# A change to a kernel

A Trainium2 kernel in Tile. Each change is traced through the code before it is run; then its result is given, and at the end why.

## The inputs

From the reference program:

~~~python
D_MODEL = 1024
BATCH = 1
SEQ = 256
DEPTH = 2
N_EVEN = (DEPTH + 1) // 2
N_ODD = DEPTH // 2
D_FF = 2816
EPS = 1e-6
ROPE_THETA = 500000.0
HEAD_DIM = 64
ROT_DIM = HEAD_DIM // 4
Q_BLOCK = 128
NEG = -1e30
BIG = 1e30
LRU_WIDTH = D_MODEL // 2
LRU_BLOCKS = 8
LRU_BLOCK_DIM = LRU_WIDTH // LRU_BLOCKS
CONV_WIDTH = 4
LRU_C = 8.0
MOBA_HEADS = (D_MODEL // 2) // HEAD_DIM
MOBA_WIDTH = MOBA_HEADS * HEAD_DIM
MOBA_BLOCK = 256
MOBA_TOPK = 3
IN0_WIDTH = 2 * LRU_WIDTH + 3 * MOBA_WIDTH
MIX0_WIDTH = LRU_WIDTH + MOBA_WIDTH
NSA_HEADS = D_MODEL // HEAD_DIM
NSA_KV_GROUPS = 2
NSA_HPG = NSA_HEADS // NSA_KV_GROUPS
CMP_LEN = 32
CMP_STRIDE = 16
SEL_BLOCK = 64
SEL_TOPK = 16
WINDOW = 512
CMP_HIDDEN = 128
NSA_QD = NSA_HEADS * HEAD_DIM
NSA_KVD = NSA_KV_GROUPS * HEAD_DIM
IN1_WIDTH = NSA_QD + 6 * NSA_KVD + 3 * NSA_HEADS
MIX1_WIDTH = NSA_QD
kernel_name = "hybrid_lru_moba_nsa_macaron_adaln"
_drawn_inputs = setup_inputs
def setup_inputs(seed: int = 0) -> dict:
    key = jax.random.key(seed)
    ks = jax.random.split(key, 24)
    f32 = jnp.float32
    D = D_MODEL
    def nrm(k, shape, s):
        return s * jax.random.normal(k, shape, f32)
    a8 = jax.random.uniform(ks[14], (N_EVEN, LRU_WIDTH), f32, 0.9, 0.999)
    sig = a8 ** (1.0 / LRU_C)
    return {
        "x": nrm(ks[0], (BATCH, SEQ, D), 1.0),
        "c": nrm(ks[1], (BATCH, D), 1.0),
        "mod_w": nrm(ks[2], (DEPTH, D, 9 * D), 0.5 * D ** -0.5),
        "mod_b": nrm(ks[3], (DEPTH, 9 * D), 0.02),
        "norm_g": 1.0 + nrm(ks[4], (DEPTH, 3, D), 0.05),
        "ffn_w1": nrm(ks[5], (DEPTH, 2, D, 2 * D_FF), D ** -0.5),
        "ffn_w2": nrm(ks[6], (DEPTH, 2, D_FF, D), D_FF ** -0.5),
        "mix0_in_w": nrm(ks[7], (N_EVEN, D, IN0_WIDTH), D ** -0.5),
        "lru_conv_w": nrm(ks[8], (N_EVEN, CONV_WIDTH, LRU_WIDTH), CONV_WIDTH ** -0.5),
        "lru_conv_b": nrm(ks[9], (N_EVEN, LRU_WIDTH), 0.02),
        "lru_wa": nrm(ks[10], (N_EVEN, LRU_BLOCKS, LRU_BLOCK_DIM, LRU_BLOCK_DIM), LRU_BLOCK_DIM ** -0.5),
        "lru_ba": nrm(ks[11], (N_EVEN, LRU_BLOCKS, LRU_BLOCK_DIM), 0.02),
        "lru_wx": nrm(ks[12], (N_EVEN, LRU_BLOCKS, LRU_BLOCK_DIM, LRU_BLOCK_DIM), LRU_BLOCK_DIM ** -0.5),
        "lru_bx": nrm(ks[13], (N_EVEN, LRU_BLOCKS, LRU_BLOCK_DIM), 0.02),
        "lru_lambda": jnp.log(sig) - jnp.log1p(-sig),
        "mix0_out_w": nrm(ks[15], (N_EVEN, MIX0_WIDTH, D), MIX0_WIDTH ** -0.5),
        "mix1_in_w": nrm(ks[16], (N_ODD, D, IN1_WIDTH), D ** -0.5),
        "cmp_pos": nrm(ks[17], (N_ODD, 2, CMP_LEN, HEAD_DIM), 0.1),
        "cmp_w1": nrm(ks[18], (N_ODD, 2, CMP_LEN * HEAD_DIM, CMP_HIDDEN), (CMP_LEN * HEAD_DIM) ** -0.5),
        "cmp_w2": nrm(ks[19], (N_ODD, 2, CMP_HIDDEN, HEAD_DIM), CMP_HIDDEN ** -0.5),
        "mix1_out_w": nrm(ks[20], (N_ODD, MIX1_WIDTH, D), MIX1_WIDTH ** -0.5),
        "final_norm_g": 1.0 + nrm(ks[21], (D,), 0.05),
    }
def setup_inputs(seed=0):
    import zlib
    import numpy as np
    out = dict(_drawn_inputs(seed))
    spreads = {}
    factors = {'norm_g': 2.819, 'lru_conv_b': 4.719, 'lru_ba': 8.0, 'lru_bx': 8.0, 'cmp_pos': 7.337}
    for name, (base, spread) in spreads.items():
        noise = np.random.default_rng([zlib.crc32(name.encode()), seed]).standard_normal(out[name].shape)
        drawn = base * np.exp(spread * noise) if base else spread * noise
        out[name] = __import__('jax').numpy.asarray(drawn.astype(out[name].dtype))
    for name, factor in factors.items():
        out[name] = (out[name] * factor).astype(out[name].dtype)
    return out
~~~

## The kernel

This version passes the check below. Parts that the changes do not touch are left out, as marked.

~~~python
from contextlib import ExitStack
import numpy as np
import concourse.bass as bass
import concourse.tile as tile
from concourse import mybir
from concourse._compat import with_exitstack
F32 = mybir.dt.float32
F32R = mybir.dt.float32r
BF16 = mybir.dt.bfloat16
ACTF = mybir.ActivationFunctionType
ALU = mybir.AluOpType
AX = mybir.AxisListType
P = 128
D = 1024
KD = 8
S = 256
# ... lines 17 to 19 left out
RAW_BUFS = 7
SPL_BUFS = 8
CST = dict(ident=(0, 128), tri=(128, 256), rot=(384, 128), ropec=(512, 256), ropes=(768, 256),
           cmask=(1024, 32), valid=(1056, 2), vsel=(1058, 512))
# ... lines 24 to 27 left out
def ffn_order(head):
# ... lines 29 to 31 left out
    for j in range(head - 2):
        seq.append(("o", j))
# ... lines 34 to 36 left out
class Stream:
    def __init__(self, nc, pool, junk, cond, wst, mst, modraw, items, on_pool):
# ... lines 39 to 41 left out
        self.items = items
        self.dma_ptr = 0
        self.ptr = 0
        self.raw = {}
        self.split = {}
        self.n_split = 0
        self.n_free = 0
        self.done_m = set()
        self.pend = []
        self.age = 0
    def issue(self, n=1000):
        while n > 0 and self.dma_ptr < len(self.items) and self.dma_ptr - self.ptr < RAW_BUFS:
            kind, i = self.items[self.dma_ptr]
            t = self.pool.tile([P, 1024], F32, tag="raw", name="raw", bufs=RAW_BUFS)
            self.nc.sync.dma_start(out=t, in_=(self.wst if kind == "w" else self.mst)[i])
            self.raw[self.dma_ptr] = t
            self.dma_ptr += 1
            n -= 1
    def flush(self):
        while self.pend:
            i, raw = self.pend.pop(0)
            self.nc.scalar.activation(out=raw, in_=raw, func=ACTF.Copy,
                                      accum_out=self.modraw[i // 8][:, i % 8:i % 8 + 1])
            self.done_m.add(i)
    def step(self):
        nc = self.nc
        self.age += 1
        if self.age == 3:
            self.flush()
        if self.ptr >= len(self.items):
            return False
        kind, i = self.items[self.ptr]
        if kind == "w":
            if self.n_split - self.n_free >= SPL_BUFS:
                return False
            raw = self.raw.pop(self.ptr)
            h = self.pool.tile([P, 1024], F32R, tag="wh", name="wh", bufs=SPL_BUFS)
            l = self.pool.tile([P, 1024], F32R, tag="wl", name="wl", bufs=SPL_BUFS)
            nc.scalar.activation(out=h, in_=raw, func=ACTF.Copy)
            eng = nc.gpsimd if i in self.on_pool else nc.vector
            eng.tensor_tensor(out=l, in0=raw, in1=h.bitcast(F32), op=ALU.subtract)
            self.split[i] = (h, l)
            self.n_split += 1
        elif kind == "p":
            raw = self.raw.pop(self.ptr)
            nc.gpsimd.tensor_tensor(out=raw, in0=raw, in1=self.cond, op=ALU.mult)
            self.pend.append((i, raw))
            self.age = 0
        else:
            raw = self.raw.pop(self.ptr)
            nc.vector.scalar_tensor_tensor(
                out=self.junk, in0=raw, scalar=1.0, in1=self.cond, op0=ALU.mult, op1=ALU.mult,
                accum_out=self.modraw[i // 8][:, i % 8:i % 8 + 1])
            self.done_m.add(i)
        self.ptr += 1
        self.issue()
        return True
    def bg(self, n=1000):
        while n > 0 and self.step():
            n -= 1
    def fill(self, ahead):
        while self.n_split - self.n_free < ahead and self.step():
            pass
    def need(self, i):
        while i not in self.split:
            assert self.step(), "stream blocked"
        return self.split[i]
    def need_m(self, i):
        while i not in self.done_m:
            if any(i == p for p, _ in self.pend):
                self.flush()
            else:
                assert self.step(), "stream blocked"
    def free(self, i):
        assert i == self.n_free
        del self.split[i]
        self.n_free += 1
@with_exitstack
def hybrid_trunk_kernel(ctx: ExitStack, tc: tile.TileContext, xT, c, wst, mst, prm_d, cst_d, wab_d, cw1_d, cw2_d,
                        outT, n0, n1):
    nc = tc.nc
    V, A, PE, G = nc.vector, nc.scalar, nc.tensor, nc.gpsimd
# ... lines 124 to 133 stand in the diff
        return accp.tile([P, 512], F32, tag="ob", name="ob")
    def mm(out, lhsT, rhs, start, stop=False):
        PE.matmul(out, lhsT, rhs, start=start, stop=stop, skip_group_check=True)
    def mm3(out, a, b, start, stop=False):
        mm(out, a[0], b[0], start)
        mm(out, a[0], b[1], False)
        mm(out, a[1], b[0], False, stop)
    def split(h, l, src):
        A.activation(out=h, in_=src, func=ACTF.Copy)
        V.tensor_tensor(out=l, in0=src, in1=h.bitcast(F32), op=ALU.subtract)
    def at(w, k):
        return w[0][:, k * P:(k + 1) * P], w[1][:, k * P:(k + 1) * P]
    ctx.enter_context(tc.manual_schedule())
    cond = const.tile([P, D], F32, name="cond")
# ... lines 148 to 150 left out
    x = const.tile([P, KD, S], F32, name="x")
    cst = const.tile([P, NCST], F32, name="cst")
    def C(name):
        o, n = CST[name]
        return cst[:, o:o + n]
# ... lines 156 to 158 left out
    junk = const.tile([P, D], BF16, name="junk")
    modraw = [const.tile([P, 8], F32, name=f"modraw{i}") for i in range(18)]
    modv = [const.tile([P, 8], F32, name=f"modv{i}") for i in range(18)]
    HH = const.tile([P, KD, S + 2], F32R, name="HH")
    HL = const.tile([P, KD, S + 2], F32R, name="HL")
# ... lines 164 to 171 left out
    def hk(k, w=S):
        return HH[:, k, 0:w], HL[:, k, 0:w]
    def preload(func):
        A.activation(out=dummy, in_=epst, func=func)
    nf0, nf = len(ffn_order(4)), len(ffn_order(2))
    base = {}
    off = 0
    for name, n in (("f00", nf0), ("m0", n0), ("f01", nf), ("f10", nf), ("m1", n1), ("f11", nf)):
        base[name] = off
        off += n
    def weave(w0, nw, ms, lead, pool_every=0):
        out, mi = [], 0
        for q in range(nw):
            out.append(("w", w0 + q))
            want = 0 if q < lead else -(-len(ms) * (q + 1 - lead) // (nw - lead - 8))
            while mi < min(want, len(ms)):
# ... lines 188 to 204 stand in the diff
        on_pool |= set([base[name] + 6, base[name] + 7] + list(range(base[name] + 10, base[name] + n - 8, 3)))
    st = Stream(nc, wp, junk, cond, wst, mst, modraw, items, on_pool)
    st.issue(2)
    nc.sync.dma_start(out=x, in_=xT)
    nc.sync.dma_start(out=cst[:, 0:P], in_=cst_d[:, 0:P])
    st.issue()
    nc.sync.dma_start(out=cst[:, P:NCST], in_=cst_d[:, P:NCST])
    ident = C("ident")
    tri = C("tri")
# ... lines 214 to 216 left out
    def softplus():
        lam = PR("lam")
        al, y, z, z2, po, mx = [sp_t[:, i] for i in range(6)]
        V.tensor_scalar(out=mx, in0=lam, scalar1=-1.0, scalar2=0.0, op0=ALU.mult, op1=ALU.max)
        V.scalar_tensor_tensor(out=al, in0=lam, scalar=-1.0, in1=lam, op0=ALU.mult, op1=ALU.min)
        A.activation(out=y, in_=al, func=ACTF.Exp)
        V.tensor_scalar(out=z, in0=y, scalar1=2.0, scalar2=None, op0=ALU.add)
        V.reciprocal(out=z, in_=z)
        V.tensor_tensor(out=z, in0=z, in1=y, op=ALU.mult)
        V.tensor_tensor(out=z2, in0=z, in1=z, op=ALU.mult)
        V.tensor_scalar(out=po, in0=z2, scalar1=1.0 / 19.0, scalar2=1.0 / 17.0, op0=ALU.mult, op1=ALU.add)
        for n in (15, 13, 11, 9, 7, 5, 3, 1):
            V.tensor_tensor(out=po, in0=po, in1=z2, op=ALU.mult)
            V.tensor_scalar(out=po, in0=po, scalar1=1.0 / n, scalar2=None, op0=ALU.add)
        V.tensor_tensor(out=po, in0=po, in1=z, op=ALU.mult)
        V.scalar_tensor_tensor(out=po, in0=po, scalar=2.0, in1=mx, op0=ALU.mult, op1=ALU.add)
        V.tensor_scalar(out=sp8, in0=po, scalar1=8.0, scalar2=None, op0=ALU.mult)
        V.tensor_scalar(out=nsp8, in0=po, scalar1=-8.0, scalar2=None, op0=ALU.mult)
    softplus()
    made = set()
    def mod_chunk(n):
        if n not in made:
            made.add(n)
            st.need_m(8 * n + 7)
            V.tensor_tensor(out=modv[n], in0=modraw[n], in1=PR("mb")[:, 8 * n:8 * n + 8], op=ALU.add)
        return modv[n]
    def gain(l, i, k0=0, k1=KD):
# ... lines 244 to 246 left out
    def params(l, i):
        if (l, i) not in cache:
            a = const.tile([P, 8], F32, name=f"amp{l}{i}")
            V.scalar_tensor_tensor(out=a, in0=mod_chunk(9 * l + 3 * i + 1), scalar=1.0, in1=gain(l, i),
                                   op0=ALU.add, op1=ALU.mult)
# ... lines 252 to 262 left out
    class Stats:
        def __init__(self):
            self.s = tmp.tile([P, 2 * S], F32, tag="sqs", name="sqs", bufs=1)
            self.sq = []
        def add(self, b):
            sq = tmp.tile([P, 2 * S], F32, tag="sq", name="sq", bufs=3)
            A.activation(out=sq, in_=x[:, 2 * b:2 * b + 2].rearrange("p k t -> p (k t)"), func=ACTF.Square)
            self.sq.append(sq)
            if b == 1 or b == 2:
                G.tensor_tensor(out=self.s, in0=self.sq[0] if b == 1 else self.s, in1=sq, op=ALU.add)
        def sums(self):
            self.bank = ob()
            parts = [f[:, o:o + S] for f in (self.s, self.sq[3]) for o in (0, S)]
            for n, f in enumerate(parts):
                for t in range(2):
                    mm(self.bank[:, t:t + 1], f[:, t * P:(t + 1) * P], ones[:, 0:1], n == 0 and t == 0, n == 3)
            rt = tmp.tile([P, 2], F32, tag="rt", name="rt")
            A.activation(out=rt, in_=self.bank[:, 0:2], func=ACTF.Sqrt, scale=1.0 / D, bias=epst)
            rs = tmp.tile([P, 2], F32, tag="rs", name="rs")
            V.reciprocal(out=rs, in_=rt)
            self.dg = tmp.tile([P, S], F32, tag="dg", name="dg", bufs=1)
# ... lines 284 to 286 left out
        def bcast(self):
            mm(self.bank[:, S:2 * S], ones, self.dg, False, True)
            rbs = tmp.tile([P, S], F32, tag="rbs", name="rbs", bufs=1)
            A.activation(out=rbs, in_=self.bank[:, S:2 * S], func=ACTF.Copy)
            return rbs
    def update(d, accs, gate):
# ... lines 293 to 299 stand in the diff
        banks = []
        ws = []
        def group(k):
            for q in range(4):
                mm3(banks[q][:, 0:S + 2], at(ws[q], k), hk(k, S + 2), k == 0, k == KD - 1)
# ... lines 305 to 307 left out
        for b in range(4):
            steps[b]()
            for d in (2 * b, 2 * b + 1):
                update(d, accs, gate)
                A.activation(out=HH[:, d, 0:S], in_=x[:, d], func=ACTF.Identity, scale=amp[:, d:d + 1])
# ... lines 313 to 320 stand in the diff
        for _ in range(4):
            banks.append(ps())
        for k in range(4):
            group(k)
# ... lines 325 to 330 left out
        for i in pieces:
            st.free(i)
        return banks, rbs
    def make_h(ks, rbs, amp, shift, between=None, fills=()):
        ts = {}
        def low(k):
            V.scalar_tensor_tensor(out=HL[:, k, 0:S], in0=ts.pop(k), scalar=shift[:, k:k + 1],
                                   in1=HH[:, k, 0:S].bitcast(F32), op0=ALU.add, op1=ALU.subtract)
        for k in ks:
            t = ts[k] = tmp.tile([P, S], F32, tag="t", name="t", bufs=3)
# ... lines 341 to 344 left out
            if k in fills:
                st.bg(1)
        if between is not None:
            between()
        low(ks[-1])
    def ffn(name, l, i, prev):
        p0 = base[name]
        head = 4 if prev is None else 2
        idx = {key: p0 + q for q, key in enumerate(ffn_order(head))}
        fp = tc.tile_pool(name=f"ffn{name}", bufs=4)
        pool = fp.__enter__() if prev is None else None
        accs = [None] * 4
        gs = {}
        def finish(j, sa, in1):
            g = pool.tile([P, S], F32, tag="g", name="g", bufs=2)
# ... lines 360 to 381 left out
        if prev is None:
# ... lines 383 to 394 left out
            for k in range(KD):
# ... lines 396 to 403 left out
                more = range(ready_q, min(8, 2 * k + 2))
# ... lines 405 to 423 left out
        else:
# ... lines 425 to 429 left out
            for j in range(2):
                ba, bb = banks[2 * j], banks[2 * j + 1]
                ta = pool.tile([P, S], F32, tag="ta", name="ta", bufs=2)
                tb = pool.tile([P, S], F32, tag="tb", name="tb", bufs=2)
                sab = pool.tile([P, 2], F32, tag="sab", name="sab", bufs=2)
# ... lines 435 to 438 left out
                s = pool.tile([P, S], F32, tag="s", name="s", bufs=2)
                A.activation(out=s, in_=ta, func=ACTF.Silu, bias=sab[:, 0:1])
                finish(j, s, lambda g, s: V.scalar_tensor_tensor(out=g, in0=tb, scalar=sab[:, 1:2], in1=s,
                                                                 op0=ALU.add, op1=ALU.mult))
        for j in range(head, NFF):
            if prev is not None and j == head:
                bank = ob()
                for k in range(KD):
                    for half in range(2):
                        w1(j, half, k, bank)
                for h in "ab":
                    st.free(idx[h, j])
            else:
                bank = ps()
                for half in range(2):
                    for k in range(KD):
                        w1(j, half, k, bank)
                    st.free(idx["ab"[half], j])
            evac(j, bank)
            o_all(j - 2)
            if j < NFF - 1:
                st.bg()
            elif name != "f11":
                st.need(base[name] + len(idx) + 5)
            if j == NFF - 3:
                gate = gate_of(l, i)
                if (l, i) != (1, 2):
                    params(l + i // 2, (i + 1) % 3)
        o_all(NFF - 2)
        def step(b):
            o_tile(NFF - 1, 2 * b)
            o_tile(NFF - 1, 2 * b + 1)
# ... lines 471 to 477 stand in the diff
        def scores(t):
            jb = jobs[t]
            s = ps()
            q, k = jb["q"], jb["k"]
            mm(s[:, 0:P], q[:, 0:P], k[:, 0:P], True, True)
            mm(s[:, P:3 * P], q[:, P:2 * P], k[:, 0:2 * P], False, True)
            nm = ap.tile([P, 2], F32, tag="nm", name="nm", bufs=3)
            p = ap.tile([P, 3 * P], F32, tag="p", name="p", bufs=4)
            for o, w, c in ((0, P, 0), (P, 2 * P, 1)):
                V.tensor_tensor_reduce(p[:, o:o + w], s[:, o:o + w], tri[:, 2 * P - w:2 * P], -1.0, 3.0e38,
                                       ALU.add, ALU.min, nm[:, c:c + 1])
            sm = ap.tile([P, 2], F32, tag="sm", name="sm", bufs=3)
# ... lines 490 to 495 left out
        def norm(t):
            nm, p, sm = state[t]
            V.reciprocal(out=sm, in_=sm)
            if jobs[t]["gate"] is not None:
                V.tensor_tensor(out=sm, in0=sm, in1=jobs[t]["gate"], op=ALU.mult)
# ... lines 501 to 503 left out
        def trans(t):
            nm, p, sm = state.pop(t)
            pt = ps()
            for b in range(3):
                PE.transpose(pt[:, b * P:(b + 1) * P], p[:, b * P:(b + 1) * P], ident)
            th = ap.tile([P, 3 * P], F32, tag="pt", name="pt", bufs=3)
            A.activation(out=th, in_=pt[:, 0:3 * P], func=ACTF.Copy)
            state[t] = th
        def pv(t):
            th = state.pop(t)
            jb = jobs[t]
            y = jb["y"]()
            mm(y[:, 0:S], jb["v"](0), th[:, 0:2 * P], jb["first"])
            mm(y[:, P:S], jb["v"](1), th[:, 2 * P:3 * P], False, jb["last"])
# ... lines 518 to 531 left out
    def rope(z, ap):
        rp = ob()
        mm(rp[:, 0:S], C("rot"), z, True, True)
        t1 = ap.tile([P, S], F32, tag="rp1", name="rp1", bufs=2)
        t2 = ap.tile([P, S], F32, tag="rp2", name="rp2", bufs=2)
        V.tensor_tensor(out=t1, in0=z, in1=C("ropec"), op=ALU.mult)
        V.tensor_tensor(out=t2, in0=rp[:, 0:S], in1=C("ropes"), op=ALU.mult)
        V.tensor_tensor(out=t1, in0=t1, in1=t2, op=ALU.add)
        return t1
    def proj(idx, out, between=()):
        w = st.need(idx)
        for k in range(KD):
            mm3(out, at(w, k), hk(k), k == 0, k == KD - 1)
            if k < len(between):
                between[k]()
        st.free(idx)
    def proj2(i0, i1, o0, o1):
        w = [st.need(i0), st.need(i1)]
        for k in range(KD):
            for o, wq in zip((o0, o1), w):
                mm3(o, at(wq, k), hk(k), k == 0, k == KD - 1)
        st.free(i0)
        st.free(i1)
    class OutProj:
        def __init__(self, p0, pool):
            self.p0 = p0
            self.yh = pool.tile([P, KD, S], F32R, name="yh", bufs=1)
# ... lines 559 to 592 stand in the diff
        qb, rbs = transition(prev, amp, shift, [p0 + q for q in range(4)])
        make_h(range(KD), rbs, amp, shift, fills=(1, 3))
        mp_ = tc.tile_pool(name="m0", bufs=1)
        mp = mp_.__enter__()
        op = OutProj(p0 + 20, mp)
# ... lines 598 to 600 left out
        with tc.tile_pool(name="lru", bufs=1) as lp:
# ... lines 602 to 611 left out
            def drain(budget):
                while side and budget > 0:
                    cost, f = side.pop(0)
# ... lines 615 to 629 left out
            def q_done(t):
                V.tensor_scalar(out=qf[0][:, t], in0=aa[:, t], scalar1=sb[:, t:t + 1], scalar2=0.125, op0=ALU.add,
# ... lines 632 to 684 left out
            side.append((0, lambda: preload(ACTF.Gelu_apprx_tanh)))
            vb = [ps(), ps()]
            for q in range(4):
                wh, wl = st.need(p0 + 12 + q)
                for kk in range(2):
                    k = 2 * q + kk
                    sl = slice(kk * 512, kk * 512 + 512)
                    for t in range(2):
                        ts = slice(t * P, (t + 1) * P)
                        mm(vb[t], HH[:, k, ts], wh[:, sl], k == 0)
                        mm(vb[t], HH[:, k, ts], wl[:, sl], False)
                        mm(vb[t], HL[:, k, ts], wh[:, sl], False, k == KD - 1)
                st.free(p0 + 12 + q)
                st.fill(6)
# ... lines 699 to 707 left out
            for t in range(4):
                b = oa()
                proj(p0 + 16 + t, b[:, 0:S])
                A.activation(out=th[:, t], in_=b[:, 0:S], func=ACTF.Gelu_apprx_tanh)
                V.tensor_tensor(out=aa[:, t], in0=rg[:, t], in1=th[:, t], op=ALU.mult)
                st.fill(6)
            preload(ACTF.Exp)
            for t in range(0, 4, 2):
                split(op.yh[:, t:t + 2], op.yl[:, t:t + 2], aa[:, t:t + 2])
        ap_ = tc.tile_pool(name="att0", bufs=2)
        ap = ap_.__enter__()
        jobs = []
        cur = {}
        for hd in range(8):
            i, e = hd // 2, hd % 2
# ... lines 723 to 729 stand in the diff
                split(op.yh[:, 4 + i], op.yl[:, 4 + i], b[:, 0:S])
                op.ready(4 + i)
            jobs.append(dict(q=qf[0][rows, i], k=qf[1][rows, i],
                             v=lambda kt, i=i, e=e: vp[:, kt, i, 64 * e:64 * e + P],
                             y=ytile, first=e == 0, last=e == 1, gate=None, done=done if e == 1 else None))
# ... lines 735 to 747 stand in the diff
            op.step(b)
# ... lines 749 to 755 stand in the diff
        banks, rbs = transition(prev, amp, shift, [p0 + q for q in range(4)])
        make_h(range(KD), rbs, amp, shift, fills=(1, 3))
        mp_ = tc.tile_pool(name="m1", bufs=1)
        mp = mp_.__enter__()
# ... lines 760 to 763 left out
        gts = mp.tile([P, 2, 48], F32, name="gts")
        kbd = mp.tile([P, 32], F32, name="kbd")
        G.memset(kbd, 0.0)
        vb4 = mp.tile([P, 4, P], F32, name="vb4")
        pc = [mp.tile([P, 2 * P], F32, name=f"pc{w}") for w in range(2)]
        cw2 = mp.tile([P, 2, P], F32, name="cw2")
        zk = mp.tile([P, S], F32, name="zk")
        zq = [mp.tile([P, S], F32, name=f"zq{w}") for w in range(2)]
        hid = [mp.tile([P, 2, 16], F32, name=f"hid{w}") for w in range(2)]
        for w in range(2):
# ... lines 774 to 785 stand in the diff
            m = cp.tile([P, 4, S], F32, name="m")
            sb = cp.tile([P, 4], F32, name="sb")
            kc = cp.tile([P, 2, S], F32, name="kc")
            b0, b1 = oa(), oa()
            proj2(p0 + 4, p0 + 5, b0[:, 0:S], b1[:, 0:S])
            for q in range(4):
                V.tensor_tensor(out=m[:, q], in0=banks[q][:, 0:S], in1=rbs, op=ALU.mult)
                V.tensor_copy(out=sb[:, q:q + 1], in_=banks[q][:, S:S + 1])
                A.activation(out=kc[:, q] if q < 2 else kf[:, q - 2], in_=m[:, q], func=ACTF.Identity,
                             bias=sb[:, q:q + 1])
            xx = []
            for w in range(2):
                t = cp.tile([P, 2, S], F32, name=f"xx{w}")
                for half in range(2):
                    for g in range(2):
                        nc.sync.dma_start(out=t[64 * half:64 * half + 64, g], in_=kc[64 * g:64 * g + 64, w])
                xx.append(t)
# ... lines 803 to 806 left out
            do_q(0, b0[:, 0:S])
            do_q(1, b1[:, 0:S])
            vb = [ps(), ps()]
            for q in range(3):
                wh, wl = st.need(p0 + 6 + q)
                for k in range(3 * q, min(3 * q + 3, KD)):
                    sl = slice((k - 3 * q) * 304, (k - 3 * q) * 304 + 304)
                    for t in range(2):
                        ts = slice(t * P, (t + 1) * P)
                        o = vb[t][:, 0:304]
                        mm(o, HH[:, k, ts], wh[:, sl], k == 0)
                        mm(o, HH[:, k, ts], wl[:, sl], False)
                        mm(o, HL[:, k, ts], wh[:, sl], False, k == KD - 1)
                st.free(p0 + 6 + q)
                st.fill(6)
            for t in range(2):
                A.activation(out=gts[:, t], in_=vb[t][:, 256:304], func=ACTF.Sigmoid)
# ... lines 824 to 828 left out
            for w in range(2):
                t = cp.tile([P, 16, 2, 15], F32, name=f"x2{w}")
                pos = PR("pos")[:, 16 * w:16 * w + 16]
                for half in range(2):
                    rows = slice(64 * half, 64 * half + 64)
                    a = xx[w][rows]
                    for g in range(2):
                        src = bass.AP(tensor=a.tensor, offset=a.offset + g * S + half,
                                      ap=[list(a.ap[0]), [2, 16], [16, 15]])
# ... lines 838 to 846 stand in the diff
                for n in (2 * q, 2 * q + 1):
# ... lines 848 to 855 stand in the diff
        ap_ = tc.tile_pool(name="att1", bufs=2)
        ap = ap_.__enter__()
        def unrope_q(w):
            zr = rope(zq[w], ap)
            for i in range(4):
                for e in range(2):
                    r = 16 * (2 * i + e)
                    nc.sync.dma_start(out=qf[w][64 * e:64 * e + 16, i], in_=zr[r:r + 16])
        scb = {}
# ... lines 865 to 871 stand in the diff
        def cmp_soft(w):
            sc = ap.tile([P, 2, 8, 16], F32, tag="sc", name="sc", bufs=2)
            sc16 = sc.rearrange("p t h c -> p (t h) c")
            cm = C("cmask").rearrange("p (t c) -> p t c", t=2)
            V.tensor_tensor(out=sc, in0=scb[w][:, 0:2 * P].rearrange("p (t h c) -> p t h c", t=2, h=8),
                            in1=cm.unsqueeze(2).to_broadcast([P, 2, 8, 16]), op=ALU.add)
            nmx = ap.tile([P, 16], F32, tag="cnm", name="cnm", bufs=2)
            V.tensor_reduce(out=nmx, in_=sc16, axis=AX.X, op=ALU.max)
            V.tensor_tensor(out=sc16, in0=sc16, in1=nmx.unsqueeze(2).to_broadcast([P, 16, 16]), op=ALU.subtract)
            A.activation(out=sc, in_=sc, func=ACTF.Exp)
            sm = ap.tile([P, 16], F32, tag="csm", name="csm", bufs=2)
            V.tensor_reduce(out=sm, in_=sc16, axis=AX.X, op=ALU.add)
            V.reciprocal(out=sm, in_=sm)
            for t in range(2):
                v = sm[:, 8 * t:8 * t + 8].rearrange("p (i g) -> p i g", g=2)
                gt = gts[:, t].rearrange("p (g i c) -> p i g c", g=2, c=3)[:, 4 * w:4 * w + 4, :, 0]
                V.tensor_tensor(out=v, in0=v, in1=gt, op=ALU.mult)
            V.tensor_scalar(out=sm[:, 0:8], in0=sm[:, 0:8], scalar1=C("valid")[:, 0:1], scalar2=None, op0=ALU.mult)
            V.tensor_tensor(out=sc16, in0=sc16, in1=sm.unsqueeze(2).to_broadcast([P, 16, 16]), op=ALU.mult)
            return sc
        def cmp_trans(w, sc):
            pt = ps()
            scf = sc.rearrange("p t h c -> p (t h c)")
            for t in range(2):
# ... lines 896 to 903 stand in the diff
            rows, cols = slice(64 * g, 64 * g + 64), slice(16 * g, 16 * g + 16)
# ... lines 905 to 934 stand in the diff
        for i in range(8):
            for g in range(2):
                for br in range(2):
                    rows = slice(64 * g, 64 * g + 64)
# ... lines 939 to 965 stand in the diff
            op.step(b)
# ... lines 967 to 979 stand in the diff
        steps[b]()
        for d in (2 * b, 2 * b + 1):
            update(d, accs, gate)
        sts.add(b)
    sts.sums()
    rbs = sts.bcast()
    for k in range(KD):
        o = tmp.tile([P, S], F32, tag="t", name="t", bufs=3)
        V.scalar_tensor_tensor(out=o, in0=x[:, k], scalar=PR("fg")[:, k:k + 1], in1=rbs, op0=ALU.mult, op1=ALU.mult)
        nc.sync.dma_start(out=outT[k], in_=o)
def _cols(w):
    n = w.shape[1] // P
    return w.reshape(KD, P, n, P).transpose(2, 1, 0, 3).reshape(n, P, KD * P)
def _ffn_pieces(w1, w2, head):
    ab = _cols(w1)
    o = w2.reshape(NFF, P, D)
    pick = {"a": ab[:NFF], "b": ab[NFF:], "o": o}
    return [pick[kind][j] for kind, j in ffn_order(head)]
def _percol(v):
    return v.reshape(-1, P).T
def _constants():
    cst = np.zeros((P, NCST), np.float32)
    def put(name, a):
        o, n = CST[name]
        cst[:, o:o + n] = a.reshape(P, n)
# ... lines 1005 to 1027 left out
    put("vsel", vs)
    return cst
def _layout(i):
    f = {k: np.asarray(v) for k, v in i.items()}
    m0 = f["mix0_in_w"][0]
# ... lines 1033 to 1039 stand in the diff
    tok = np.concatenate([vs, vw, gl], axis=1).reshape(KD, P, 304)
    tp = np.zeros((3, P, 1024), np.float32)
    for n in range(3):
        t = tok[3 * n:3 * n + 3]
# ... lines 1044 to 1050 stand in the diff
    prm = np.zeros((P, NPRM), np.float32)
    def put(name, a):
        o, n = PRM[name]
        prm[:, o:o + n] = a.reshape(P, n)
    put("ng", _percol(f["norm_g"]))
    put("fg", _percol(f["final_norm_g"]))
    put("mb", _percol(f["mod_b"]))
    put("cw", f["lru_conv_w"][0].reshape(4, 4, P).transpose(2, 1, 0))
# ... lines 1059 to 1062 left out
    put("pos", f["cmp_pos"][0].reshape(2, 16, 2, 64).transpose(2, 3, 0, 1))
# ... lines 1064 to 1068 left out
    cw1 = f["cmp_w1"][0].reshape(2, 16, P, P).transpose(2, 0, 1, 3)
    cw2 = np.concatenate([f["cmp_w2"][0]] * 2, axis=2).transpose(1, 0, 2)
    arrays = dict(
        xT=f["x"][0].T.reshape(KD, P, S).transpose(1, 0, 2),
        c=f["c"].reshape(D),
        wst=np.stack(pieces),
        mst=f["mod_w"].transpose(0, 2, 1).reshape(2 * 72, P, D),
        prm=prm, cst=_constants(), wab=wab, cw1=cw1, cw2=cw2)
    return {k: np.ascontiguousarray(v) for k, v in arrays.items()}, len(p_m0), len(p_m1)
def kernel(**inputs):
    import concourse.bacc as _bacc
    from concourse.bass_utils import run_bass_kernel_spmd as _run
    arrays, n0, n1 = _layout(inputs)
    nc = _bacc.Bacc("TRN2", target_bir_lowering=False, num_devices=1)
    args = [nc.dram_tensor(k, a.shape, mybir.dt.from_np(a.dtype), kind="ExternalInput").ap()
            for k, a in arrays.items()]
    args.append(nc.dram_tensor("outT", (KD, P, S), F32, kind="ExternalOutput").ap())
    with tile.TileContext(nc) as tc:
        hybrid_trunk_kernel(tc, *args, n0, n1)
    r = _run(nc, [arrays], core_ids=[0])
    o = np.asarray(r.results[0]["outT"])
    return np.ascontiguousarray(o.reshape(D, S).T).reshape(1, S, D)
~~~

## The check

Each version is built for the chip and then run in the instruction-level simulator with its race detector on. The run must end, and the outputs must be finite and agree with the reference within bounds. A version can fail by a data race, a semaphore race, a deadlock, NaN or inf, wrong values, a read of memory that it has not written, or a refusal by the build. The simulator fills memory that was never written with NaN and refuses most reads of bytes that still belong to an earlier tile. Tile gives a tile its slot at its first write; tiles of one tag take their slots in the order in which the code first writes them, while other ready work may be reordered; a deadlock over slots is found when the kernel is built.

## Change 1, to the kernel above

~~~diff
--- before.py
+++ after.py
@@ -124,10 +124,20 @@
     const = ctx.enter_context(tc.tile_pool(name="const", bufs=1))
     wp = ctx.enter_context(tc.tile_pool(name="wp", bufs=1))
     tmp = ctx.enter_context(tc.tile_pool(name="tmp", bufs=2))
-    psp = ctx.enter_context(tc.tile_pool(name="psp", bufs=4, space=bass.MemoryType.PSUM))
     accp = ctx.enter_context(tc.tile_pool(name="accp", bufs=2, space=bass.MemoryType.PSUM))
+    banks4 = ExitStack()
+    ctx.callback(banks4.close)
+    psq = {}
+    def banks_for(name, n, n_y):
+        banks4.close()
+        psq["ps"] = banks4.enter_context(tc.tile_pool(name=name, bufs=n, space=bass.MemoryType.PSUM))
+        if n_y:
+            psq["y"] = banks4.enter_context(tc.tile_pool(name=name + "y", bufs=n_y, space=bass.MemoryType.PSUM))
+    banks_for("psp", 4, 0)
     def ps():
-        return psp.tile([P, 512], F32, tag="ps", name="ps")
+        return psq["ps"].tile([P, 512], F32, tag="ps", name="ps")
+    def ybank():
+        return psq["y"].tile([P, 512], F32, tag="y", name="y")
     def oa():
         return accp.tile([P, 512], F32, tag="oa", name="oa")
     def ob():
@@ -188,17 +198,24 @@
                 out.append(("p" if pool_every and mi % pool_every == 0 else "m", ms[mi]))
                 mi += 1
         return out
+    def spread(w0, ms, kinds):
+        out, n = [], len(ms)
+        for q in range(8):
+            out.append(("w", w0 + q))
+            out += [(kinds[i % len(kinds)], ms[i]) for i in range(n * q // 8, n * (q + 1) // 8)]
+        return out
     items = []
     for k in range(KD):
         items += [("m", 8 + k), ("m", k)]
         if k < 4:
             items += [("w", 2 * k), ("w", 2 * k + 1)]
     items += weave(8, nf0 - 8, list(range(16, 52)), 10, 4)
-    items += [("w", base["m0"] + q) for q in range(n0 - 2)] + [("p", i) for i in range(52, 64)]
-    items += [("w", base["m0"] + q) for q in range(n0 - 2, n0)]
+    items += [("w", base["m0"] + q) for q in range(n0 - 8)]
+    items += spread(base["m0"] + n0 - 8, range(52, 64), "p")
     items += weave(base["f01"], nf, list(range(64, 104)), 8)
-    items += weave(base["f10"], nf, list(range(104, 136)), 8)
-    items += [("w", base["m1"] + q) for q in range(n1)]
+    items += weave(base["f10"], nf, list(range(104, 112)), 8)
+    items += [("w", base["m1"] + q) for q in range(n1 - 8)]
+    items += spread(base["m1"] + n1 - 8, range(112, 136), "pm")
     items += weave(base["f11"], nf, list(range(136, 144)), 8)
     on_pool = set(range(8))
     for name, n in (("m0", n0), ("m1", n1)):
@@ -293,7 +310,7 @@
         V.scalar_tensor_tensor(out=x[:, d], in0=accs[d // 2][:, d % 2 * S:d % 2 * S + S], scalar=gate[:, d:d + 1],
                                in1=x[:, d], op0=ALU.mult, op1=ALU.add)
     def transition(prev, amp, shift, pieces):
-        steps, accs, gate, slow = prev
+        steps, accs, gate = prev
         split(HH[:, :, S], HL[:, :, S], shift)
         preload(ACTF.Sqrt)
         sts = Stats()
@@ -313,8 +330,6 @@
                 if d >= 1:
                     low(d - 1)
             sts.add(b)
-            if b < 3 and slow:
-                st.fill(SPL_BUFS)
         low(KD - 1)
         for i in pieces:
             ws.append(st.need(i))
@@ -471,7 +486,7 @@
             if b == 3:
                 st.free(idx["o", NFF - 1])
                 fp.__exit__(None, None, None)
-        return [lambda b=b: step(b) for b in range(4)], accs, gate, False
+        return [lambda b=b: step(b) for b in range(4)], accs, gate
     def attention(jobs, ap, filler):
         n = len(jobs)
         state = {}
@@ -559,34 +574,25 @@
             self.yl = pool.tile([P, KD, S], F32R, name="yl", bufs=1)
             self.accs = [None] * 4
             self.todo = []
-            self.late = []
-            self.seen = set()
-        def one(self, d, k):
+        def one(self, k, d):
             b = d // 2
             if self.accs[b] is None:
-                self.accs[b] = (oa, oa, ps, ob)[b]()
-            mm3(self.accs[b][:, d % 2 * S:d % 2 * S + S], at(st.need(self.p0 + d), k),
-                (self.yh[:, k], self.yl[:, k]), b not in self.seen, k == KD - 1)
-            self.seen.add(b)
+                self.accs[b] = oa() if b < 2 else ob()
+            mm3(self.accs[b][:, d % 2 * S:d % 2 * S + S], at(st.need(self.p0 + k), d),
+                (self.yh[:, k], self.yl[:, k]), k == 0 and d % 2 == 0, k == KD - 1)
+            if d == KD - 1:
+                st.free(self.p0 + k)
         def ready(self, k):
-            self.todo += [(d, k) for d in range(4)]
-            self.late += [(d, k) for d in (4, 5)]
+            self.todo += [(k, d) for d in range(KD)]
         def some(self, n):
-            while n > 0 and self.todo and self.todo[0][1] != KD - 1:
+            while n > 0 and self.todo and self.todo[0][0] != KD - 1:
                 self.one(*self.todo.pop(0))
-                n -= 1
-        def more(self, n):
-            while n > 0 and self.late and self.late[0][1] != KD - 1:
-                self.one(*self.late.pop(0))
                 n -= 1
         def step(self, b):
             if b == 0:
                 self.some(100)
             for d in (2 * b, 2 * b + 1):
-                for k in range(KD):
-                    if (d, k) in self.todo + self.late or d > 5:
-                        self.one(d, k)
-                st.free(self.p0 + d)
+                self.one(KD - 1, d)
     def mixer0(prev):
         amp, shift = params(0, 1)
         p0 = base["m0"]
@@ -723,7 +729,7 @@
             rows = slice(64 * e, 64 * e + 64)
             def ytile(i=i, e=e):
                 if e == 0:
-                    cur[i] = ob()
+                    cur[i] = ybank()
                 return cur[i]
             def done(i=i):
                 b = cur.pop(i)
@@ -735,13 +741,13 @@
         for k in range(4):
             op.ready(k)
         def filler(t):
-            op.some(3)
-            if t >= 8:
-                op.more(4)
             st.flush()
+            op.some(5 if t < 8 else 8)
             st.fill(6)
             st.bg(1)
+        banks_for("att0", 3, 1)
         attention(jobs, ap, filler)
+        st.flush()
         gate = gate_of(0, 1)
         params(0, 2)
         def step(b):
@@ -749,7 +755,8 @@
             if b == 3:
                 ap_.__exit__(None, None, None)
                 mp_.__exit__(None, None, None)
-        return [lambda b=b: step(b) for b in range(4)], op.accs, gate, True
+                banks_for("psp", 4, 0)
+        return [lambda b=b: step(b) for b in range(4)], op.accs, gate
     def mixer1(prev):
         amp, shift = params(1, 1)
         p0 = base["m1"]
@@ -774,12 +781,13 @@
             G.memset(hid[w], 0.0)
         G.memset(zk[64:128], 0.0)
         nc.sync.dma_start(out=cw2, in_=cw2_d)
-        def do_q(i, b):
+        def do_q(i, b, fill=True):
             A.activation(out=qf[i // 4][:, i % 4], in_=b, func=ACTF.Copy, scale=0.125)
             for e in range(2):
                 r = 16 * (2 * (i % 4) + e)
                 nc.sync.dma_start(out=zq[i // 4][r:r + 16], in_=qf[i // 4][64 * e:64 * e + 16, i % 4])
-            st.fill(6)
+            if fill:
+                st.fill(6)
         with tc.tile_pool(name="cmp", bufs=1) as cp:
             cw1 = cp.tile([P, 2, 16, P], F32, name="cw1")
             nc.sync.dma_start(out=cw1, in_=cw1_d)
@@ -838,9 +846,6 @@
                         V.tensor_tensor(out=t[rows, :, g, :], in0=src,
                                         in1=pos[rows].unsqueeze(2).to_broadcast([64, 16, 15]), op=ALU.add)
                 x2.append(t)
-            b = oa()
-            proj(p0 + 9, b[:, 0:S])
-            do_q(2, b[:, 0:S])
             hb = ps()
             def hidden(w, q):
                 o = hb[:, 32 * w:32 * w + 32].rearrange("p (g c) -> p g c", g=2)[:, :, 0:15]
@@ -848,8 +853,8 @@
                     mm(o, cw1[:, w, n], x2[w][:, n], w == 0 and n == 0, n == 15)
             for w in range(2):
                 b = oa()
-                proj(p0 + 10 + w, b[:, 0:S], [lambda w=w, q=q: hidden(w, q) for q in range(8)])
-                do_q(3 + w, b[:, 0:S])
+                proj(p0 + 9 + w, b[:, 0:S], [lambda w=w, q=q: hidden(w, q) for q in range(8)])
+                do_q(2 + w, b[:, 0:S])
                 o = hb[:, 32 * w:32 * w + 32].rearrange("p (g c) -> p g c", g=2)[:, :, 0:15]
                 A.activation(out=hid[w][:, :, 0:15], in_=o, func=ACTF.Gelu_apprx_tanh)
             preload(ACTF.Exp)
@@ -865,7 +870,7 @@
         def cmp_scores(i):
             w = i // 4
             if i % 4 == 0:
-                scb[w] = ps()
+                scb[w] = ob()
             for t in range(2):
                 c = t * P + 32 * (i % 4)
                 mm(scb[w][:, c:c + 32], qf[w][:, i % 4, t * P:(t + 1) * P], kbd, i % 4 == 0 and t == 0, i % 4 == 3)
@@ -896,8 +901,8 @@
                 PE.transpose(pt[:, t * P:t * P + P], scf[:, t * P:t * P + P], ident)
             A.activation(out=pc[w], in_=pt[:, 0:2 * P], func=ACTF.Copy)
         b = oa()
-        proj(p0 + 12, b[:, 0:S])
-        do_q(5, b[:, 0:S])
+        proj(p0 + 11, b[:, 0:S])
+        do_q(4, b[:, 0:S])
         bk = ps()
         mm(bk[:, 0:32], cw2[:, 0], hid[0].rearrange("p g c -> p (g c)"), True, True)
         for g in range(2):
@@ -905,30 +910,41 @@
             A.activation(out=kbd[rows, cols], in_=bk[rows, cols], func=ACTF.Copy)
         hid4 = ap.tile([P, 4, 32], F32, name="hid4", bufs=1)
         V.tensor_copy(out=hid4, in_=hid[1].rearrange("p g c -> p (g c)").unsqueeze(1).to_broadcast([P, 4, 32]))
-        bv = ps()
-        mm(bv[:, 0:P], hid4.rearrange("p a c -> p (a c)"), cw2[:, 1], True, True)
-        V.tensor_tensor(out=vb4, in0=bv[:, 0:P].unsqueeze(1).to_broadcast([P, 4, P]),
-                        in1=C("vsel").rearrange("p (a d) -> p a d", a=4), op=ALU.mult)
         zr = rope(zk, ap)
         for w in range(2):
             for g in range(2):
                 r = 16 * (2 * w + g)
                 nc.sync.dma_start(out=kf[64 * g:64 * g + 16, w], in_=zr[r:r + 16])
         b = oa()
-        proj(p0 + 13, b[:, 0:S])
-        do_q(6, b[:, 0:S])
+        proj(p0 + 12, b[:, 0:S])
+        do_q(5, b[:, 0:S], False)
         for i in range(4):
             cmp_scores(i)
         unrope_q(0)
         sc0 = cmp_soft(0)
+        st.fill(6)
+        bv = ps()
+        mm(bv[:, 0:P], hid4.rearrange("p a c -> p (a c)"), cw2[:, 1], True, True)
+        V.tensor_tensor(out=vb4, in0=bv[:, 0:P].unsqueeze(1).to_broadcast([P, 4, P]),
+                        in1=C("vsel").rearrange("p (a d) -> p a d", a=4), op=ALU.mult)
         b = oa()
-        proj(p0 + 14, b[:, 0:S])
-        do_q(7, b[:, 0:S])
-        for i in range(4, 8):
-            cmp_scores(i)
-        cmp_trans(0, sc0)
-        unrope_q(1)
-        sc1 = cmp_soft(1)
+        proj(p0 + 13, b[:, 0:S])
+        do_q(6, b[:, 0:S])
+        late = {}
+        def q7(k):
+            if k == 0:
+                late["b"] = oa()
+                late["w"] = st.need(p0 + 14)
+            b = late["b"][:, 0:S]
+            mm3(b, at(late["w"], k), hk(k), k == 0, k == KD - 1)
+            if k == KD - 1:
+                st.free(p0 + 14)
+                do_q(7, b, False)
+        def soft1():
+            late["sc"] = cmp_soft(1)
+        todo = [lambda k=k: q7(k) for k in range(KD)] + [lambda: cmp_trans(0, sc0)]
+        todo += [lambda i=i: cmp_scores(i) for i in range(4, 8)] + [lambda: None] * 6
+        todo += [lambda: unrope_q(1), soft1, lambda: None, lambda: None, lambda: cmp_trans(1, late["sc"])]
         op = OutProj(p0 + 15, ap)
         jobs = []
         cur = {}
@@ -939,27 +955,30 @@
                     first, last = g == 0 and br == 0, g == 1 and br == 1
                     def ytile(i=i, first=first):
                         if first:
-                            y = cur[i] = ob()
-                            mm(y[:, 0:S], vb4[:, i % 4], pc[i // 4], True)
+                            cur[i] = ybank()
                         return cur[i]
                     def done(i=i):
                         b = cur.pop(i)
+                        mm(b[:, 0:S], vb4[:, i % 4], pc[i // 4], False, True)
                         split(op.yh[:, i], op.yl[:, i], b[:, 0:S])
                         op.ready(i)
                     hd = 8 * g + i
                     jobs.append(dict(q=qf[i // 4][rows, i % 4], k=kf[rows, br],
                                      v=lambda kt, br=br, g=g: vp[:, kt, br, 64 * g:64 * g + P],
-                                     y=ytile, first=False, last=last, gate=gts[:, :, 3 * hd + 1 + br],
+                                     y=ytile, first=first, last=False, gate=gts[:, :, 3 * hd + 1 + br],
                                      done=done if last else None))
         def filler(t):
-            if t == 2:
-                cmp_trans(1, sc1)
-            op.some(2)
-            if t >= 32:
-                op.more(4)
+            for _ in range(3):
+                if todo:
+                    todo.pop(0)()
+            st.flush()
+            op.some(2 if t < 32 else 6)
+            st.fill(6)
             if t % 2 == 0:
-                st.fill(6)
+                st.bg(1)
+        banks_for("att1", 3, 1)
         attention(jobs, ap, filler)
+        st.flush()
         gate = gate_of(1, 1)
         params(1, 2)
         def step(b):
@@ -967,13 +986,14 @@
             if b == 3:
                 ap_.__exit__(None, None, None)
                 mp_.__exit__(None, None, None)
-        return [lambda b=b: step(b) for b in range(4)], op.accs, gate, True
+                banks_for("psp", 4, 0)
+        return [lambda b=b: step(b) for b in range(4)], op.accs, gate
     r = ffn("f00", 0, 0, None)
     r = mixer0(r)
     r = ffn("f01", 0, 2, r)
     r = ffn("f10", 1, 0, r)
     r = mixer1(r)
-    steps, accs, gate, _ = ffn("f11", 1, 2, r)
+    steps, accs, gate = ffn("f11", 1, 2, r)
     preload(ACTF.Sqrt)
     sts = Stats()
     for b in range(4):
@@ -1033,7 +1053,7 @@
     xw, gw, qw, kw, vw = np.split(m0, 5, axis=1)
     p_m0 = list(_cols(qw)) + list(_cols(xw)) + list(_cols(kw))
     p_m0 += list(vw.reshape(4, 2, P, 512).transpose(0, 2, 1, 3).reshape(4, P, 1024))
-    p_m0 += list(_cols(gw)) + list(_cols(f["mix0_out_w"][0]))
+    p_m0 += list(_cols(gw)) + list(f["mix0_out_w"][0].reshape(KD, P, D))
     m1 = f["mix1_in_w"][0]
     q, kc, vc, ks, vs, kw, vw, gl = np.split(m1, [1024 + 128 * n for n in range(7)], axis=1)
     q = q.reshape(D, 2, 8, 64).transpose(0, 2, 1, 3).reshape(D, D)
@@ -1044,7 +1064,7 @@
         tp[n, :, :304 * len(t)] = t.transpose(1, 0, 2).reshape(P, -1)
     ow = f["mix1_out_w"][0].reshape(2, 8, 64, D).transpose(1, 0, 2, 3).reshape(D, D)
     qt = list(_cols(q))
-    p_m1 = [_cols(kc)[0], _cols(vc)[0], _cols(ks)[0], _cols(kw)[0]] + qt[:2] + list(tp) + qt[2:] + list(_cols(ow))
+    p_m1 = [_cols(kc)[0], _cols(vc)[0], _cols(ks)[0], _cols(kw)[0]] + qt[:2] + list(tp) + qt[2:] + list(ow.reshape(KD, P, D))
     w1, w2 = f["ffn_w1"], f["ffn_w2"]
     pieces = (_ffn_pieces(w1[0, 0], w2[0, 0], 4) + p_m0 + _ffn_pieces(w1[0, 1], w2[0, 1], 2)
               + _ffn_pieces(w1[1, 0], w2[1, 0], 2) + p_m1 + _ffn_pieces(w1[1, 1], w2[1, 1], 2))
~~~

### Trace

1. Hunks in order.
- Pools: `psp` (4 PSUM banks) becomes a reopenable pool. `banks_for` gives either 4 `ps` or 3 `ps` + 1 `y`; `accp` keeps tags `oa`, `ob` with 2 each.
- Items: `spread` puts modulation items among the last 8 weights of m0 (12 of kind `p`) and m1 (24, alternating `p`, `m`). This touches tag `raw`, 7 slots.
- `transition`, `ffn` return: `slow` and its fill go.
- `OutProj`: loop k outer, d inner; accumulators on `oa`, `oa`, `ob`, `ob`; frees per k.
- mixer0: `ybank`, filler order, pool swaps.
- mixer1: `do_q` option, projections renumbered, `cmp_scores` on `ob`, work moved into `todo`, compressed term moved to `done`.
- `_layout`: output weights become row pieces.

2. PSUM count. `accp` takes 2 tags x 2 = 4 banks. psp takes 4, and att0 or att1 takes 3 + 1 = 4. The total is 8, the bank count that the Trainium skill's PSUM page gives. `banks4.close()` precedes each reopening, and the callback is registered after `accp` is entered, so closing is last-in first-out. In step(3), `banks_for("psp", 4, 0)` comes before the transition's four `banks.append(ps())`, and `op.accs` live in `accp`. Closed.

3. Weights. `f["mix0_out_w"][0].reshape(KD, P, D)` makes piece k rows 128k to 128k+127; `at(w, d)` takes columns 128d onward. That is contraction k, output block d, as `one(k, d)` needs. `ow` keeps its row order (i, g, 64), which matches `yh[:, i]`. Counts stay 28 and 23. In mixer1, q2..q7 are pieces 9..14: `p0 + 9 + w` with `do_q(2 + w)`, 11 with 4, 12 with 5, 13 with 6, 14 with 7. Closed.

4. Accumulation flags. Bank b starts with `k == 0 and d % 2 == 0`. For d = 1, k = 0 there is no start. The first matmul cleared the whole bank's bits, so these columns overwrite, and later ones add: the skill's first idiom for two groups in a bank. For y in mixer1, the first job starts over columns 0:256, and `done` adds `vb4` x `pc` before `split` reads. Closed.

5. Free order. `free` asserts `i == self.n_free`. `one` frees p0+0..p0+6 through `some`, then p0+7 at d = 7. In mixer1, q7 frees p0+14 in filler 2, before any `op` work on p0+15, provided the pipeline of job 3 has not finished sooner. The attention loop is left out, but fillers past t = 32 show a lag. Closed as far as printed.

6. mixer1 `todo`. There are 8 + 1 + 4 + 6 + 5 = 24 entries, three per filler, so fillers 0..7. `cmp_trans(0)` (entry 8) runs in filler 2, and pc[0] is first read in `done` of job 3. scb[1] (`ob`) starts in filler 3. `unrope_q(1)`, also `ob`, is entry 19, filler 6; soft1 is entry 20, also filler 6. `accs[2]` takes `ob` in the third filler that has output work. With a lag of two or more that is filler 7 or later, after both are traced. The exact lag is left out; no fault is shown.

7. Modulation needs. `params(0, 2)` reads items up to 63, the end of m0's spread. `params(1, 1)` needs up to 111, inside f10's weave. `params(1, 2)` needs up to 135, the end of m1's spread. Closed.

8. Stream with `p` items. A `p` step multiplies on GpSimd and appends `(i, raw)` to `pend`; the slot's last access is the Copy in `flush`. `flush` runs when `age == 3`, from `need_m`, or explicitly. Does the new mixer0 pattern ever reach age 3? Counts per weight, 12q//8, are 1, 2, 1, 2, 1, 2, 1, 2. Positions:
- 0 w20, 1 p52, 2 w21, 3 p53, 4 p54, 5 w22, 6 p55, 7 w23, 8 p56, 9 p57, 10 w24, 11 p58, 12 w25.

Age goes: p52 sets 0; w21 gives 1; p53 gives 2, then 0; p54 gives 1, then 0; w22 1; p55 2, then 0; and so on. Age never reaches 3. Only an explicit flush helps.

9. How far does the stream run before the first filler's flush? After the v loop frees p0+15, `st.fill(6)` brings splits through w21, so p52 is pending. The four gate projections free p0+16..p0+19, each followed by `st.fill(6)`:
- after p0+16: p53, p54, w22;
- after p0+17: p55, w23;
- after p0+18: p56, p57, w24;
- after p0+19: p58, w25.

That printed loop has no flush. Then come `preload`, the `yh` splits and attention, whose filler flushes only later. In the old list, w0..w25 held no `p`, so the same fill ended exactly at w25 with nothing pending; `bg(1)` then took one `p` per filler.

10. Slots at w25. Pending p52..p58 are seven raw tiles, at positions 1, 3, 4, 6, 8, 9, 11, and `RAW_BUFS = 7`. w25's raw tile at position 12 therefore needs an eighth slot. Its DMA waits for a pending tile's release, and that is the Copy in `flush`. w25's split, `nc.scalar.activation(out=h, in_=raw, ...)`, stands ahead of that Copy on ScalarE, whose queue the skill's PSUM page calls strict FIFO. ScalarE waits for the w25 DMA, the DMA waits for a slot, and the slot waits for ScalarE: a cycle, if issue follows the written order.

11. Could something break it? If slots rotate, the block comes sooner: position 8 waits for p52, and w24's DMA queues behind it on sync. Lines 699 to 707 lie between p52 and the gate loop. A flush there would leave six pending: with slots taken from any free one, one slot would then carry w24 and w25 in turn, while rotating slots would make w24's DMA wait for p53. `tc.manual_schedule()` suggests that the code's order is kept. Were the scheduler free to lift the ready Copies ahead of the blocked split, the cycle would dissolve. These two points are the open ones.

12. m1 spread: w p m p, w m p m. After the second p: w 1, m 2, p at age 3 flushes. At most two or so stay pending, below seven. Fillers flush as well. Closed.

13. Rest. y has one slot: `done` reads it before the next i's first write, in program order, so nothing circles. `ps` falls to three during attention, but the third output accumulator no longer takes one. Closed.

14. Weighing: addresses, weights, flags and banks close. The one fault is the raw-slot cycle in mixer0, between seven unflushed `p` tiles and w25. It is met when slots are assigned, and it rests on ScalarE keeping the written order with no flush in the omitted lines. The forecast is a deadlock found at build, with real doubt left by step 11.

Verdict before the run: it deadlocks (chance of passing: 42 in 100).

### Result

The version deadlocked.

~~~text
DeadlockException: Deadlock detected!
Tile raw_3385 (needed by I-3386, InstDMACopy from kernel.py::56) is waiting for a slot of tag 'raw' (without tag= or offset=, a tile's tag is its name) of pool 'wp' (bufs=7); all of that tag's slots are held by raw_3074, raw_3150, raw_3188, raw_3261, raw_3322, raw_3328, raw_3379.
If the tiles on a line above must be live at the same time, raise bufs= for their tag or give some of them another tag.
  line 1106, in kernel: with tile.TileContext(nc) as tc:
~~~

## Trying a fix

Step 10 found it. The seven holders, raw_3074 to raw_3379, fit p52 to p58, and raw_3385 fits w25's tile, with I-3386 its load. A flush inside the gate loop, where those fills run, must release pending tiles before w25's split.

~~~diff
--- before.py
+++ after.py
@@ -717,4 +717,5 @@
                 A.activation(out=th[:, t], in_=b[:, 0:S], func=ACTF.Gelu_apprx_tanh)
                 V.tensor_tensor(out=aa[:, t], in0=rg[:, t], in1=th[:, t], op=ALU.mult)
+                st.flush()
                 st.fill(6)
             preload(ACTF.Exp)
~~~

Each gate iteration now writes the pending Copies before its fill, which adds at most two `p` tiles. Only p58 is then pending at w25, so its load finds a slot. The m1 spread flushes by age and in its fillers. The flush adds no tile. The remaining risk is a fault hidden behind this one, such as the `ob` banks shared by `cmp_scores`, `rope` and `accs` in mixer1, whose order rests on the left-out attention loop. A pass is likely. Chance of passing: 83 in 100.

The patched version passed the check.

The run confirms that flushing pending `p` tiles in the gate loop before each `st.fill(6)` removes the deadlock, and that nothing fatal hid behind it, the `ob` order in mixer1 included; the patched version was not run on a chip. The patch cures the fault and keeps the whole change. It shortens the Copy's delay there: ScalarE takes the pending Copies before the next fill. Counting the pending tiles in the limit of `issue` would not be enough alone: with seven pending no load is issued, and the step for w25 finds no entry at `self.raw.pop(self.ptr)`, so a flush is needed there as well.

## Why change 1 failed

The rule that decides the case comes from the code. `issue` limits loads with `self.dma_ptr - self.ptr < RAW_BUFS`, but a `p` step advances `ptr` while its tile stays in `pend` until the Copy in `flush`. The limit therefore protects the slots only if the flush is written before the first split that needs one of them.

Before the change the item order supplied this: w0 to w25 of m0 stood ahead of the twelve `p` items, and the attention filler flushed before it stepped.

On a chip. The build stops while the instructions are being ordered, so no program exists and nothing reaches a chip.

The trace in hindsight. Step 10 decided it, on the counts of steps 8 and 9; recounted, these hold. Steps 9 to 11 rested on left-out lines, and steps 10 and 11 on a guess that the written order is kept. The failed build settles both: no flush freed a tile in time, and the Copies were not lifted ahead. The exact lag in steps 5 and 6 rested on left-out lines too; the patched version leaves those parts unchanged and passes. No second fault was named, and none showed.

To carry over. When work items are reordered in a stream whose prefetch limit counts from the consume pointer, count the tiles that are already consumed but still await a deferred last access, and check that the flush releasing them is not queued behind an instruction that waits, directly or through a load, for one of their slots.
